# A change to a kernel

A Trainium2 kernel in raw Bass. Each change is traced through the code before it is run; then its result is given, and at the end why.

## The inputs

From the reference program:

~~~python
D_MODEL = 1024
BATCH = 1
SEQ = 1024
DEPTH = 1
POOL_WINDOWS = (2, 4, 8, 16)
N_POOL_GROUPS = len(POOL_WINDOWS)
POOL_WIDTH = D_MODEL
POOL_GROUP = POOL_WIDTH // N_POOL_GROUPS
HEAD_DIM = 64
N_Q_HEADS = D_MODEL // HEAD_DIM
N_KV_HEADS = 2
GQA_GROUP = N_Q_HEADS // N_KV_HEADS
WINDOW = 128
BLOCK = 128
ROPE_DIM = HEAD_DIM // 4
ROPE_THETA = 500000.0
Q_WIDTH = N_Q_HEADS * HEAD_DIM
KV_WIDTH = N_KV_HEADS * HEAD_DIM
D_FF = 2816
CONV_WIDTH = 3
EPS = 1e-6
IN_WIDTH = POOL_WIDTH + Q_WIDTH + 2 * KV_WIDTH + 2 * D_MODEL
DEPTH_2 = 2
CTX_LEN = 256
GRID_W = 64
Q_BLOCK = 128
ROPE_THETA_2 = 10000.0
NORM_EPS = 1e-6
N_MIXERS = 2
GQA_HEADS = 16
GQA_KV_HEADS = 4
GQA_GROUP_2 = GQA_HEADS // GQA_KV_HEADS
GQA_HEAD_DIM = 64
GQA_WIDTH = GQA_HEADS * GQA_HEAD_DIM
GQA_KV_WIDTH = GQA_KV_HEADS * GQA_HEAD_DIM
GQA_IN_COLS = 2 * GQA_KV_WIDTH + 2 * GQA_WIDTH
GQA_CTX_COLS = 2 * GQA_KV_WIDTH
MLA_HEADS = 16
MLA_NOPE = 64
MLA_ROPE = 32
MLA_V = 64
MLA_Q_LORA = 384
def setup_inputs(seed=0):
    out = dict(first_inputs(seed))
    for name, value in second_inputs(seed + 1).items():
        if name != "x":
            out[name + "_2"] = value
    return out
def setup_inputs(seed=0):
    import zlib
    import numpy as np
    out = dict(_drawn_inputs(seed))
    spreads = {}
    factors = {'b_gate': 2.956,
     'q_norm': 8.0,
     'k_norm': 8.0,
     'sinks': 8.0,
     'conv_b': 4.179,
     'ctx_2': 8.0,
     'c_ctx_2': 4.734,
     'l0_b_mod_2': 8.0,
     'l0_norm_2': 8.0,
     'l0_q_norm_2': 8.0,
     'l0_k_norm_2': 8.0,
     'l1_b_mod_2': 8.0,
     'l1_norm_2': 8.0,
     'l1_kv_a_norm_2': 8.0,
     'l1_q_a_norm_2': 8.0,
     'l1_w_q_b_2': 5.495,
     'l1_q_norm_2': 8.0,
     'l1_k_nope_norm_2': 8.0,
     'l1_k_rope_norm_2': 8.0}
    for name, (base, spread) in spreads.items():
        noise = np.random.default_rng([zlib.crc32(name.encode()), seed]).standard_normal(out[name].shape)
        drawn = base * np.exp(spread * noise) if base else spread * noise
        out[name] = __import__('jax').numpy.asarray(drawn.astype(out[name].dtype))
    for name, factor in factors.items():
        out[name] = (out[name] * factor).astype(out[name].dtype)
    return out
~~~

## The kernel

This version passes the check below. Parts that the changes do not touch are left out, as marked.

~~~python
from contextlib import ExitStack
import numpy as np
import concourse.bass as bass
from concourse import mybir
F32 = mybir.dt.float32
R32 = mybir.dt.float32r
I32 = mybir.dt.int32
ALU = mybir.AluOpType
ACT = mybir.ActivationFunctionType
AX = mybir.AxisListType
P = 128
D = 1024
KT = D // P
S = 1024
CTX = 256
N = S + CTX
C = 512
# ... lines 18 to 26 left out
CHUNKS_ALL = [(0, C), (C, C), (S, CTX)]
# ... lines 28 to 76 left out
def mixed_program(nc, A, out):
    ctx = ExitStack()
    with ctx:
        def sem(name):
            return ctx.enter_context(nc.semaphore(name))
# ... lines 82 to 100 left out
        blocks = base.sb("blocks", [P, P], R32)
        zero = base.sb("zero", [P, 1])
        PBX = ctx.enter_context(nc.psum_tensor("PBX", [P, 3 * C], F32))
        PB = [PBX[:, b * C:b * C + C] for b in range(3)]
        PMX = ctx.enter_context(nc.psum_tensor("PMX", [P, 3 * C], F32))
        PD = [ctx.enter_context(nc.psum_tensor(f"PD{b}", [P, C], F32)) for b in range(2)]
        BANK = [PB[0][:, :], PB[1][:, :], PB[2][:, :], PMX[:, 0:C], PMX[:, C:2 * C], PMX[:, 2 * C:3 * C]]
        SIDE = [PD[0][:, :], PD[1][:, :]]
        def vec(name, k=0, rows=P):
            at = VEC_AT[name] + k
            return VEC[0:rows, at:at + 1]
# ... lines 112 to 150 left out
        def split_panel(pool, st, s, pair, used, idx):
            pool.wait_ge(w_loaded[s], pair * 16 + 16)
# ... lines 153 to 157 left out
            pool.tensor_tensor(w_lo[s][:, 0:st.cols], w_stage[s][:, 0:st.cols],
                               w_hi[s][:, 0:st.cols].bitcast(F32), ALU.subtract).then_inc(w_split, 1)
        def split_hi(act, st, s, pair, used, idx, cols=None):
            cols = st.cols if cols is None else cols
            act.wait_ge(w_loaded[s], pair * 16 + 16)
# ... lines 163 to 165 left out
        def split_lo(dve, st, s, idx, cols=None):
            cols = st.cols if cols is None else cols
            dve.wait_ge(w_hi_done, idx + (st.p0 + 1))
            dve.tensor_tensor(w_lo[s][:, 0:cols], w_stage[s][:, 0:cols], w_hi[s][:, 0:cols].bitcast(F32),
                              ALU.subtract).then_inc(w_split, 1)
# ... lines 171 to 181 left out
        def split_stream(pool, st, norm=None):
# ... lines 183 to 199 left out
        def ring_sp(sp, st, beside=None):
# ... lines 201 to 218 left out
        def project(pe, st, chunks, HH, HL, banks, kt=KT, ready=None, beside=None, first=None, sums=None, tail=None):
# ... lines 220 to 281 left out
        def add_residual(dve, st, chunks, banks, gate=None, beside=None, to=None):
            U = 2 * len(chunks)
            dve.wait_ge(unit_evac, EVAC_CREDIT + st.u0)
            def body(i, last):
                for u in range(U):
# ... lines 287 to 290 left out
                    ps = BANK[u % banks][:, 0:n]
                    if gate is None:
                        dve.tensor_tensor(x, ps, x, ALU.add).then_inc(unit_evac, 1)
# ... lines 294 to 303 left out
        def setup_sp(sp):
            for k in range(KT):
                sp.dma_start(X0[:, k, 0:C], A["x"][:, k, 0:C]).then_inc(x_loaded[0], 16)
            sp.dma_start(VEC[:, :], A["vec"]).then_inc(vec_loaded, 16)
# ... lines 308 to 346 left out
        def mods_finish(dve, l):
# ... lines 348 to 353 left out
            dve.scalar_tensor_tensor(out=MOD_A[l][:, :, :], in0=MOD[:, 24 * l + 8:24 * l + 16, :], scalar=1.0,
                                     in1=g, op0=ALU.add, op1=ALU.mult).then_inc(mod_params, 1)
            dve.wait_ge(mod_params, l + 1)
        norm_sems = [sem(f"norm_{x}") for x in ("squares", "sum", "rsqrt", "scaled", "hi", "lo")]
        norms_before = [0, 0]
        class Norm:
            def __init__(self, name, scope, chunks, gain, shift, HH, HL, src, first=0, kt=KT, dim=D, ring=4):
# ... lines 361 to 366 left out
                self.sq, self.acc, self.rs, self.t, self.hi, self.lo = norm_sems
# ... lines 368 to 370 left out
            def act(self, act, loaded=None):
                kt = self.kt
                act.preload_act_table_set(LN_EXP)
                def square(ci, k):
# ... lines 375 to 378 left out
                    if j >= self.RING:
                        act.wait_ge(self.acc, self.j0 + j - self.RING + 1)
                    act.activation(self.SQ[j % self.RING][:, 0:n], self.src[:, self.first + k, o:o + n], ACT.Square)\
                       .then_inc(self.sq, 1)
                for k in range(kt):
                    square(0, k)
                for ci, (o, n) in enumerate(self.chunks):
# ... lines 386 to 388 left out
                    act.wait_ge(self.acc, self.j0 + (ci + 1) * kt)
                    if ci >= 2:
                        act.wait_ge(self.t, self.j0 + (ci - 1) * kt)
                    r = self.RS[ci % 2][:, 0:n]
                    act.activation(r, SIDE[ci % 2][:, 0:n], ACT.Ln, bias=EPS, scale=1.0 / self.dim).then_inc(self.rs, 1)
                    act.wait_ge(self.rs, 2 * (self.c0 + ci) + 1)
                    act.activation(r, r, ACT.Exp, scale=-0.5).then_inc(self.rs, 1)
                    for k in range(kt):
                        j = ci * kt + k
                        act.wait_ge(self.t, self.j0 + j + 1)
# ... lines 399 to 402 left out
            def pe(self, pe):
                for ci, (o, n) in enumerate(self.chunks):
                    if ci >= 2:
                        pe.wait_ge(self.rs, 2 * (self.c0 + ci) - 2)
                    elif ci == 0 and self.c0:
                        pe.wait_ge(self.rs, 2 * self.c0)
                    for k in range(self.kt):
                        j = ci * self.kt + k
                        pe.wait_ge(self.sq, self.j0 + j + 1)
                        pe.matmul(SIDE[ci % 2][:, 0:n], ones[:, :].bitcast(F32), self.SQ[j % self.RING][:, 0:n],
                                  start=(k == 0), stop=(k == self.kt - 1)).then_inc(self.acc, 1)
            def ready(self, pe):
                return lambda c, k: pe.wait_ge(self.lo, self.j0 + c * self.kt + k + 1)
            def dve(self, dve):
                for ci, (o, n) in enumerate(self.chunks):
                    dve.wait_ge(self.rs, 2 * (self.c0 + ci) + 2)
                    def low(k):
                        j = ci * self.kt + k
                        dve.wait_ge(self.hi, self.j0 + j + 1)
                        dve.scalar_tensor_tensor(out=self.HL[:, k, o:o + n], in0=self.T[j % 2][:, 0:n],
                                                 scalar=self.shift(k, ci), in1=self.HH[:, k, o:o + n].bitcast(F32),
                                                 op0=ALU.add, op1=ALU.subtract).then_inc(self.lo, 1)
                    for k in range(self.kt):
                        j = ci * self.kt + k
                        if j >= 2:
                            dve.wait_ge(self.lo, self.j0 + j - 1)
                        elif self.j0:
                            dve.wait_ge(self.lo, self.j0)
                        dve.scalar_tensor_tensor(out=self.T[j % 2][:, 0:n], in0=self.src[:, self.first + k, o:o + n],
                                                 scalar=self.gain(k, ci), in1=self.RS[ci % 2][:, 0:n],
                                                 op0=ALU.mult, op1=ALU.mult).then_inc(self.t, 1)
# ... lines 434 to 436 left out
        ahead_sems = [sem(f"ahead_{x}") for x in ("squares", "added", "sums", "rsqrt", "scaled", "hi", "lo")]
        ahead_before = [0, 0, 1]
        class NormAhead:
            def __init__(self, st, chunks, gain, shift, T):
# ... lines 441 to 444 left out
                self.sq, self.acc, self.sum, self.rs, self.t, self.hi, self.lo = ahead_sems
# ... lines 446 to 451 left out
            def act_squares(self, act):
                U, upp = 2 * self.nch, self.st.upp
                def square(i, u):
# ... lines 455 to 459 left out
                    act.activation(SQ[u % 2][:, 0:n], X[:, bass.ds(i * 2 + s, 1), o:o + n].rearrange("p o n -> p (o n)"),
                                   ACT.Square).then_inc(self.sq, 1)
# ... lines 462 to 474 left out
            def pool_add(self, pool, i, s, x):
# ... lines 476 to 478 left out
                pool.wait_ge(self.sq, i * U + (self.j0 + u + 1))
                pool.wait_ge(self.acc, i * U + (self.a0 + u + 1))
                pool.tensor_tensor(ACC[:, o:o + n], ACC[:, o:o + n], SQ[u % 2][:, 0:n], ALU.add).then_inc(self.acc, 1)
            def pe_sum(self, pe, c):
                o, n = self.chunks[c]
                if c == 2:
                    pe.wait_ge(self.rs, 2 * self.c0 + 2)
                pe.wait_ge(self.acc, self.a0 + 1 + (KT - 1) * self.nch + self.order.index(c) + 1)
                pe.matmul(SIDE[c % 2][:, 0:n], ones[:, :].bitcast(F32), ACC[:, o:o + n], start=True, stop=True).then_inc(self.sum, 1)
            def act_rsqrt(self, act, c):
# ... lines 489 to 491 left out
                act.activation(r, SIDE[c % 2][:, 0:n], ACT.Ln, bias=EPS, scale=1.0 / D).then_inc(self.rs, 1)
                act.wait_ge(self.rs, 2 * (self.c0 + c) + 1)
                act.activation(r, r, ACT.Exp, scale=-0.5).then_inc(self.rs, 1)
# ... lines 495 to 504 left out
            def ready(self, pe):
                return lambda c, k: pe.wait_ge(self.lo, self.j0 + c * KT + k + 1)
            def dve(self, dve):
                for c, (o, n) in enumerate(self.chunks):
                    dve.wait_ge(self.rs, 2 * (self.c0 + c) + 2)
                    def low(k):
                        j = self.j0 + c * KT + k
                        dve.wait_ge(self.hi, j + 1)
                        dve.scalar_tensor_tensor(out=self.HL[:, k, o:o + n], in0=self.T[k % 2][:, 0:n],
                                                 scalar=self.shift(k, c), in1=self.HH[:, k, o:o + n].bitcast(F32),
                                                 op0=ALU.add, op1=ALU.subtract).then_inc(self.lo, 1)
                    for k in range(KT):
# ... lines 517 to 519 left out
                        dve.scalar_tensor_tensor(out=self.T[k % 2][:, 0:n], in0=X[:, k, o:o + n], scalar=self.gain(k, c),
                                                 in1=ACC[:, o:o + n], op0=ALU.mult, op1=ALU.mult).then_inc(self.t, 1)
# ... lines 522 to 556 left out
        def pool_pe(pe):
            project(pe, STREAM["u"], CHUNKS_X, HH, HL, 4, ready=norm1.ready(pe), first="together")
            st = STREAM["pool"]
            for g in range(4):
# ... lines 561 to 563 left out
                for m in range(2):
                    for c, (o, n) in enumerate(CHUNKS_X):
                        u = g * 4 + m * 2 + c
                        unit_begin(pe, st.u0 + u, 4)
                        for k in range(2):
                            w = slice(k * 256 + m * P, k * 256 + m * P + P)
                            mm = split3(pe, BANK[u % 4], w_hi[s][:, w], w_lo[s][:, w],
                                        POOLH[:, 2 * g + k, o:o + n], POOLL[:, 2 * g + k, o:o + n], k == 0, k == 1)
                        mm.then_inc(units_done, 1)
        def pool_act(act):
            st, sp_ = STREAM["u"], STREAM["pool"]
            def mixed(u):
                act.wait_ge(units_done, sp_.u0 + u + 1)
                tile = u // 2
                act.activation(MIX[:, tile, (u % 2) * C:(u % 2) * C + C], BANK[u % 4], ACT.Copy,
                               scale=vec("pool_scale", tile)).then_inc(unit_evac, 1)
            for j in range(8):
                if j:
                    act.wait_ge(pool_res, j)
                for c in range(2):
                    u = 2 * j + c
                    act.wait_ge(units_done, st.u0 + u + 1)
                    act.activation(UP[:, PAD + c * C:PAD + c * C + C], BANK[u % 4], ACT.Copy).then_inc(unit_evac, 1)
# ... lines 587 to 596 left out
        def pool_dve(dve):
# ... lines 598 to 602 left out
            for j in range(8):
# ... lines 604 to 614 left out
                dve.tensor_tensor(src[:, PAD:2 * PAD], src[:, PAD:2 * PAD], CORR[:, g * PAD:(g + 1) * PAD], ALU.mult)\
# ... lines 616 to 619 left out
                dve.scalar_tensor_tensor(out=res[:, PAD:], in0=src[:, PAD:], scalar=1.0 / WINDOWS[g], in1=UP[:, PAD:],
                                         op0=ALU.mult, op1=ALU.subtract).then_inc(pool_res, 1)
                dve.wait_ge(pool_hi, j + 1)
                dve.tensor_tensor(POOLL[:, j, :], res[:, PAD:], POOLH[:, j, :].bitcast(F32), ALU.subtract)\
                   .then_inc(pool_lo, 1)
                dve.wait_ge(pool_lo, j + 1)
        class HeadBuffers:
            def __init__(self, name, scope):
                def two(what, dt=F32):
                    return [scope.sb(f"{name}_{what}{b}", [P, C], dt) for b in range(2)]
                self.ZG, self.SQ, self.RS = two("zg"), two("sq"), two("rs")
                self.QH, self.QL = two("qh", R32), two("ql", R32)
                self.ZS, self.T1 = scope.sb(f"{name}_zs", [P, C]), scope.sb(f"{name}_t1", [P, C])
        head_sems = [sem(f"heads_{x}") for x in ("squares", "mean", "rsqrt", "link", "split", "stored0", "stored1")]
        heads_before = [0, 0]
        class Heads:
            def __init__(self, units, bufs, rows, dim, gain, sums, tables, mask, evacuated=None):
                self.evacuated = unit_evac if evacuated is None else evacuated
                self.b, self.rows, self.dim, self.gain, self.sums = bufs, rows, dim, gain, sums
                self.tables, self.mask = tables, mask
                self.links = 6 if tables else 2
                (self.sq, self.mean, self.rs, self.link, self.split, *self.stored) = head_sems
                self.j0, self.l0 = heads_before
                heads_before[0] += units
                heads_before[1] += units * self.links
            def act_raw(self, act, j, b, ps, n):
                act.wait_ge(self.split, j + (self.j0 + 1))
# ... lines 647 to 652 stand in the diff
                act.activation(r, SIDE[b][0:self.rows, 0:n], ACT.Ln, bias=EPS, scale=1.0 / self.dim).then_inc(self.rs, 1)
                act.wait_ge(self.rs, j * 2 + (2 * self.j0 + 1))
                act.activation(r, r, ACT.Exp, scale=-0.5).then_inc(self.rs, 1)
            def dve_finish(self, dve, evac, j, b, o, n, pair):
                r, B = self.rows, self.b
                zg, zs, t1 = B.ZG[b][0:r, 0:n], B.ZS[0:r, 0:n], B.T1[0:r, 0:n]
                step = [0]
                def link(ins):
                    step[0] += 1
                    ins.then_inc(self.link, 1)
                    dve.wait_ge(self.link, j * self.links + (self.l0 + step[0]))
                dve.wait_ge(self.evacuated, evac)
                dve.wait_ge(self.split, j + (self.j0 + 2))
                if self.tables:
                    cos, sin = self.tables
                    dve.tensor_tensor(t1, zg, cos[0:r, o:o + n], ALU.mult).then_inc(self.link, 1)
                    step[0] += 1
                    link(dve.stream_shuffle(zs, zg, self.mask))
                    link(dve.tensor_tensor(zs, zs, sin[0:r, o:o + n], ALU.mult))
                    link(dve.tensor_tensor(t1, t1, zs, ALU.add))
                dve.wait_ge(self.rs, j * 2 + (2 * self.j0 + 2))
                link(dve.tensor_tensor(t1, t1 if self.tables else zg, B.RS[b][0:r, 0:n], ALU.mult))
                dve.wait_ge(self.stored[b], pair * 32 + (16 * self.j0 + 32))
                link(dve.tensor_copy(B.QH[b][0:r, 0:n], t1))
                dve.tensor_tensor(B.QL[b][0:r, 0:n], t1, B.QH[b][0:r, 0:n].bitcast(F32), ALU.subtract)\
                   .then_inc(self.split, 1)
            def pe_mean(self, pe, j, b, n):
                pe.wait_ge(self.sq, j + (self.j0 + 1))
                r = self.rows
                pe.matmul(SIDE[b][0:r, 0:n], self.sums.bitcast(F32), self.b.SQ[b][0:r, 0:n], start=True, stop=True)\
                  .then_inc(self.mean, 1)
            def begin(self, dve):
                if self.j0:
                    return
                dve.sem_inc(self.split, 2)
                for b in range(2):
                    dve.sem_inc(self.stored[b], 32)
            def sp_store(self, sp, j, b, dst_hi, dst_lo, rows, n):
                sp.wait_ge(self.split, j + (self.j0 + 3))
                sp.dma_start(dst_hi, self.b.QH[b][rows, 0:n].bitcast(F32)).then_inc(self.stored[b], 16)
                sp.dma_start(dst_lo, self.b.QL[b][rows, 0:n].bitcast(F32)).then_inc(self.stored[b], 16)
        def body_units(st, chunks, per_panel=1):
            return [(s, m, c, o, n) for s in range(2) for m in range(per_panel) for c, (o, n) in enumerate(chunks)]
        def lagged(eng, st, U, begin, finish, finish_first=False, after=None):
# ... lines 697 to 708 left out
        def heads_act(act, hd, st, chunks, banks, per_panel=1):
# ... lines 710 to 712 left out
            def begin(i, u):
                n = units[u][4]
                act.wait_ge(units_done, i * U + (st.u0 + u + 1))
                hd.act_raw(act, i * U + u, u % 2, BANK[u % banks][0:hd.rows, 0:n], n)
            lagged(act, st, U, begin, lambda i, u: hd.act_scale(act, i * U + u, u % 2, units[u][4]), finish_first=True,
                   after=lambda i, last, s: next_hi(act, st, i, last, s))
        def heads_dve(dve, hd, st, chunks, per_panel=1):
# ... lines 720 to 722 left out
            def body(i, last):
                for u in range(U):
                    if (u + 1) % (U // 2) == 0:
                        next_lo(dve, st, i, last, 2 * u // U)
                    hd.dve_finish(dve, i * U + (EVAC_CREDIT + st.u0 + u + 1), i * U + u, u % 2, units[u][3], units[u][4],
                                  i * (U // 2) + u // 2)
            pairs(dve, st.panels // 2, body)
        def heads_pe(pe, hd, st, chunks, banks, HH, HL, kt=KT, per_panel=1, width=P, ready=None):
            units = body_units(st, chunks, per_panel)
            U = len(units)
            def products(i, u):
# ... lines 734 to 737 left out
                ps = BANK[u % banks][0:width, 0:n]
# ... lines 739 to 746 left out
        def heads_sp(sp, hd, st, chunks, stores, per_panel=1):
            units = body_units(st, chunks, per_panel)
            U = len(units)
            def body(i, last):
                load_next(sp, st, i, last)
                for u, (s, m, c, o, n) in enumerate(units):
                    rows, hi, lo = stores(i, s, m, o, n)
# ... lines 754 to 756 left out
            for b in range(2):
                sp.wait_ge(hd.stored[b], 32 + 16 * (hd.j0 + total))
        class Values:
            def __init__(self, name, scope, width):
# ... lines 761 to 763 left out
                self.hi, self.stored = sem(f"{name}_hi"), [sem(f"{name}_stored{b}") for b in range(2)]
            def units(self, tiles, panels):
                return [(s, t) for s in range(panels) for t in range(tiles)]
            def pe(self, pe, st, first, panels, tiles, u_first, HH, HL, kt, banks):
                for j, (s, t) in enumerate(self.units(tiles, panels)):
# ... lines 769 to 772 left out
                    ps = BANK[(u_first + j) % banks][:, 0:self.width]
# ... lines 774 to 779 left out
            def act(self, act, st, panels, tiles, u_first, banks):
                for j, _ in enumerate(self.units(tiles, panels)):
                    act.wait_ge(units_done, st.u0 + u_first + j + 1)
                    if j >= 2:
                        act.wait_ge(self.stored[j % 2], 32 * (j // 2))
                    act.activation(self.VH[j % 2][:, :], BANK[(u_first + j) % banks][:, 0:self.width], ACT.Copy).then_inc(self.hi, 1)
            def dve(self, dve, st, panels, tiles, u_first, banks):
                for j, _ in enumerate(self.units(tiles, panels)):
                    dve.wait_ge(self.hi, j + 1)
                    dve.tensor_tensor(self.VL[j % 2][:, :], BANK[(u_first + j) % banks][:, 0:self.width],
                                      self.VH[j % 2][:, :].bitcast(F32), ALU.subtract).then_inc(unit_evac, 1)
            def sp(self, sp, st, panels, tiles, u_first):
                for j, (s, t) in enumerate(self.units(tiles, panels)):
                    sp.wait_ge(unit_evac, EVAC_CREDIT + st.u0 + u_first + j + 1)
                    for d, v in ((vh_d, self.VH), (vl_d, self.VL)):
                        sp.dma_start(d[t, :, s * self.width:(s + 1) * self.width], v[j % 2][:, :].bitcast(F32))\
                          .then_inc(self.stored[j % 2], 16)
                n = tiles * panels
                for b in range(2):
                    sp.wait_ge(self.stored[b], 32 * ((n + 1 - b) // 2))
        q1 = Scope()
        hb1 = HeadBuffers("heads1", q1)
# ... lines 802 to 809 left out
        def rope1_dve(dve):
            count = [0]
            def link(ins):
# ... lines 813 to 834 left out
        def rope1_sign(dve):
            dve.wait_ge(rope_sin, 2)
            dve.tensor_scalar(SIN1[:, :], SIN1[:, :], vec("sin_sign"), None, ALU.mult).then_inc(rope_link, 1)
# ... lines 838 to 848 left out
        def kv1_sp(sp):
# ... lines 850 to 854 left out
            for b in range(2):
                sp.wait_ge(heads_k1.stored[b], 32 + 16 * (heads_k1.j0 + 2))
# ... lines 857 to 884 left out
        B = P
# ... lines 886 to 917 left out
        SQ = [x_scope.sb(f"norm_sq{b}", [P, C], side="right") for b in range(2)]
# ... lines 919 to 943 left out
        def swa_sp(sp):
# ... lines 945 to 966 left out
            def load_panel(j):
                nxt, idx = (GATES, j) if j < GATES.panels else (GATES.next, j - GATES.panels)
                sp.wait_ge(w_split, SPLIT_CREDIT + GATES.p0 + j - 1)
                sp.dma_start(w_stage[j % 2][:, :], panel_src(nxt, idx)).then_inc(w_loaded[j % 2], 16)
# ... lines 971 to 1091 left out
        def swa_act(act):
            act.preload_act_table_set(LN_EXP)
            sc = 64 ** -0.5
            def gate(m):
# ... lines 1096 to 1099 left out
                act.activation(z, z, ACT.Exp, scale=-1.0).then_inc(a1["gate_link"], 1)
# ... lines 1101 to 1105 left out
                act.activation(dst, z, ACT.Exp, scale=-1.0).then_inc(a1["gate"], 1)
            def row(K):
# ... lines 1108 to 1115 left out
                act.activation(swa_Q2[q][64:65, :, t * B:(t + 1) * B], bc[64:65], ACT.Copy).then_inc(a1["link"], 1)
                es = swa_ES[(K // 2) % 4][64:128, K % 2]
                for h in range(2):
                    at = VEC_AT["sinks"] + 2 * p + h
                    act.activation(es[:, h, :], bc[64:128, h, :], ACT.Exp, scale=sc, bias=VEC[64:128, at:at + 1])\
                       .then_inc(a1["row"] if h else a1["link"], 1)
            def probs(K):
# ... lines 1123 to 1127 left out
                act.activation(swa_PF[K % 2][:, :, 0:m], s, ACT.Exp, scale=sc).then_inc(a1["exp"], 1)
# ... lines 1129 to 1132 left out
            def rden(f):
# ... lines 1134 to 1138 left out
                act.activation(swa_RD[0:64], swa_RD[0:64], ACT.Exp, scale=-1.0).then_inc(a1["rden"], 1)
# ... lines 1140 to 1159 left out
        def swa_pool(pool):
# ... lines 1161 to 1165 left out
            def panel_lo(j):
                pool.wait_ge(w_hi_done, GATES.p0 + j + 1)
                pool.tensor_tensor(w_lo[j % 2][:, :], w_stage[j % 2][:, :], w_hi[j % 2][:, :].bitcast(F32),
                                   ALU.subtract).then_inc(w_split, 1)
# ... lines 1170 to 1174 left out
            for K in range(STEPS):
# ... lines 1176 to 1180 left out
                pool.tensor_tensor(swa_PL[K % 4][:, :, 0:m], swa_PF[K % 2][:, :, 0:m],
                                   swa_PH[K % 4][:, :, 0:m].bitcast(F32), ALU.subtract).then_inc(a1["lo"], 1)
# ... lines 1183 to 1370 left out
        def ffn_act(act):
            act.wait_ge(conv_pad, 2)
            for g, (f0, nf) in enumerate(FFN_GROUPS):
                st = STREAM[f"up{g}"]
                act.wait_ge(unit_evac, EVAC_CREDIT + st.u0)
                with act.Fori(0, nf) as i:
                    for u in range(4):
# ... lines 1378 to 1381 left out
                        act.activation(CU[s][:, 2 + c * C:2 + c * C + C], BANK[u], ACT.Copy).then_inc(unit_evac, 1)
# ... lines 1383 to 1386 left out
        def ffn_dve(dve):
# ... lines 1388 to 1391 left out
            for g, (f0, nf) in enumerate(FFN_GROUPS):
                st = STREAM[f"up{g}"]
                with dve.Fori(0, nf) as i:
                    for s in range(2):
# ... lines 1396 to 1401 left out
                        dve.tensor_scalar(y, CU[s][:, 2:2 + S], w(2), VEC[:, bass.ds(i + (VEC_AT["conv_b"] + col), 1)],
                                          ALU.mult, ALU.add).then_inc(conv_step, 1)
                        for j in (1, 0):
                            dve.wait_ge(conv_step, i * 6 + (6 * f0 + CR_CONV + 3 * s + 2 - j))
                            dve.scalar_tensor_tensor(out=y, in0=CU[s][:, j:j + S], scalar=w(j), in1=y,
                                                     op0=ALU.mult, op1=ALU.add).then_inc(conv_step, 1)
# ... lines 1408 to 1410 left out
                    dve.tensor_tensor(h, CY[0][:, :], CY[1][:, :], ALU.mult).then_inc(hidden, 1)
                    dve.wait_ge(hidden, i * 3 + (3 * f0 + CR_HID + 1))
                    dve.tensor_tensor(CY[1][:, :], CY[0][:, :], CY[1][:, :], ALU.mult).then_inc(hidden, 1)
                    dve.wait_ge(hidden, i * 3 + (3 * f0 + CR_HID + 2))
                    dve.tensor_tensor(l, CY[1][:, :], h.bitcast(F32), ALU.subtract).then_inc(hidden, 1)
# ... lines 1416 to 1420 left out
        class SiluGates:
# ... lines 1422 to 1434 left out
            def act(self, act):
                if not self.before:
                    for u in range(self.U):
                        act.sem_inc(self.stored[u], 16)
                with act.Fori(0, self.st.panels // 2) as i:
                    for u in range(self.U):
                        n = self.chunks[u % len(self.chunks)][1]
                        act.wait_ge(units_done, i * self.U + (self.st.u0 + u + 1))
                        act.wait_ge(self.stored[u], i * 16 + (self.before + 16))
                        act.activation(self.G[u][:, 0:n], BANK[u % self.banks][:, 0:n], ACT.Silu).then_inc(unit_evac, 1)
            def sp(self, sp):
                def body(i, last):
                    load_next(sp, self.st, i, last)
                    for u in range(self.U):
# ... lines 1449 to 1451 left out
                        sp.dma_start(gate_d[bass.ds(i * 2 + (self.st.first + s), 1), :, o:o + n].rearrange("o p n -> (o p) n"),
                                     self.G[u][:, 0:n]).then_inc(self.stored[u], 16)
                pairs(sp, self.st.panels // 2, body)
                for u in range(self.U):
                    sp.wait_ge(self.stored[u], self.before + 16 * (self.st.panels // 2 + 1))
# ... lines 1457 to 1462 left out
        class Attention:
# ... lines 1464 to 1579 left out
            def pe(self, pe):
# ... lines 1581 to 1586 left out
                def maxima(i, q, c, t, tile, first_of_head, head, MX=PMX, free=CR_R):
# ... lines 1588 to 1591 left out
                    pe.wait_ge(self.red, i * (2 * self.NT) + (tile + free))
# ... lines 1593 to 1646 left out
            def act(self, act):
# ... lines 1648 to 1666 left out
                def rden(i, k):
# ... lines 1668 to 1674 left out
                    act.activation(self.RD[:, 0:n], self.RD[:, 0:n], ACT.Exp, scale=-1.0).then_inc(self.rden, 1)
# ... lines 1676 to 1682 left out
            def low(self, eng, i, k):
                n = self.chunks[self.steps[k][1]][1]
                eng.wait_ge(self.hi, i * self.SB + (k + 1))
                eng.tensor_tensor(self.PL[k % 4][:, 0:n], self.PF[k % 4][:, 0:n], self.PH[k % 4][:, 0:n].bitcast(F32),
                                  ALU.subtract).then_inc(self.lo_dve if self.dve_lo(k) else self.lo_pool, 1)
# ... lines 1688 to 1694 left out
            def dve(self, dve):
# ... lines 1696 to 1712 left out
                def final(i, k):
# ... lines 1714 to 1724 left out
                    dve.tensor_tensor(m, self.T[h, 0:n], self.G[h, o:o + n], ALU.mult).then_inc(self.fin, 1)
# ... lines 1726 to 1783 left out
        NT = N // P
# ... lines 1785 to 1787 left out
        def l0v_pe(pe):
            st = STREAM["l0_v"]
            pe.wait_ge(unit_evac, EVAC_CREDIT + st.u0)
            for group in (range(0, 3), range(3, 6), range(6, NT)):
                for half in range(2):
                    if group[0] == 0:
                        pe.wait_ge(w_split, SPLIT_CREDIT + st.p0 + half + 1)
                    for t in group:
# ... lines 1796 to 1798 left out
                        for k in range(4 * half, 4 * half + 4):
                            w = slice(k % 4 * 256, k % 4 * 256 + 256)
                            mm = split3(pe, BANK[t % 4][:, 0:256], LH[:, k, tok], LL[:, k, tok], w_hi[half][:, w],
# ... lines 1802 to 1804 left out
        def l0v_act(act):
            values0.act(act, STREAM["l0_v"], 1, NT, 0, 4)
        def l0v_dve(dve):
            values0.dve(dve, STREAM["l0_v"], 1, NT, 0, 4)
# ... lines 1809 to 1811 left out
        gqa = Attention("gqa", tmp, CHUNKS_ALL, (range(NT), range(NT), range(S // P, NT)), 64 ** -0.5, "gqa", MIX0, gqa_first)
# ... lines 1813 to 1832 left out
        def l0out_dve(dve):
# ... lines 1834 to 1840 left out
            add_residual(dve, STREAM["l0_out"], CHUNKS_ALL, 3, gate=l0_gate, beside=beside)
# ... lines 1842 to 1855 left out
        l1norm = NormAhead(STREAM["l0_out"], CHUNKS_ALL, *modulated(1),
# ... lines 1857 to 1865 left out
        tables1_loaded, kr_link, kr_stored = sem("tables1_loaded"), sem("kr_link"), sem("kr_stored")
        kr_sq, kr_sum, kr_rs = sem("kr_squares"), sem("kr_sum"), sem("kr_rsqrt")
        raw = Scope()
        RAW = raw.sb("lora_raw", [P, 5, N])
        no_shift = lambda k, c: zero[:, :]
        tmp = Scope()
        norm_qa = Norm("norm_qa", tmp, CHUNKS_X, lambda k, c: vec("l1_qa_gain", k), no_shift, QAH, QAL, RAW, 0, 3, 3 * P, 2)
        tmp.close()
        tmp = Scope()
        norm_kv = Norm("norm_kv", tmp, CHUNKS_ALL, lambda k, c: vec("l1_kv_gain", k), no_shift, KVH, KVL, RAW, 3, 2, 2 * P, 2)
        tmp.close()
# ... lines 1877 to 1885 stand in the diff
        VH = [tmp2.sb(f"l1v_hi{b}", [P, C], R32) for b in range(V_RING)]
        VL = [tmp2.sb(f"l1v_lo{b}", [P, C], R32) for b in range(V_RING)]
        v_stored = [sem(f"l1v_stored{b}") for b in range(V_RING)]
        tmp2.close()
        kva.close()
        early1 = Scope()
        mla_first = head_buffers("mla", early1, 0, "mla", S, "right")
        G1 = [tmp.sb(f"l1_gate{c}", [P, C]) for c in range(2)]
        g1_stored = [sem(f"l1_gate_stored{c}") for c in range(2)]
        tmp.close()
        lora.close()
        def load_panel(sp, st, idx):
            if idx >= st.panels:
                st, idx = st.next, idx - st.panels
            if st is None:
                return
            s = idx % 2
            cols = 576 if st.name == "l1_qg" and s == 0 else st.cols
            sp.wait_ge(w_split, SPLIT_CREDIT + st.p0 + idx - 1)
            sp.dma_start(w_stage[s][:, 0:cols], panel_src(st, idx)[:, 0:cols]).then_inc(w_loaded[s], 16)
# ... lines 1906 to 1910 left out
        def split_rest(pool, s, cols, idx):
            pool.wait_ge(w_hi_done, idx)
            pool.tensor_tensor(w_lo[s][:, 0:cols], w_stage[s][:, 0:cols], w_hi[s][:, 0:cols].bitcast(F32), ALU.subtract)\
                .then_inc(w_split, 1)
        def l1_pool(pool):
# ... lines 1916 to 1924 left out
            panel(knv, 2, 1024, v_done, 10)
            panel(knv, 3, 1024, kn_done, 12)
            panel(qg, 0, 576, v_done, 20)
            panel(qg, 1, 1024, kn_done, 24)
# ... lines 1929 to 1935 left out
        def l1a_sp(sp):
            st = STREAM["l1_a"]
            load_panel(sp, st, 2)
            load_panel(sp, st, 3)
            sp.wait_ge(x_parked, 16 * KT)
            sp.wait_ge(l1norm.t, l1norm.j0 + 3 * KT)
            for t in range(2):
                sp.dma_start(TAB1[t][:, :], A["tables"][2 + t, :, :]).then_inc(tables1_loaded, 16)
            for idx in range(4, 8):
                load_panel(sp, st, idx)
        L1A_UNITS = [(s, c) for s in range(6) for c in range(2 if s < 3 else 3)]
        def l1a_pe(pe):
            st = STREAM["l1_a"]
            def product(u, k):
                s, c = L1A_UNITS[u]
                o, n = CHUNKS_ALL[c]
                w = slice(k * P, (k + 1) * P)
                return split3(pe, BANK[u % 6][:, 0:n], w_hi[s % 2][:, w], w_lo[s % 2][:, w], EH[:, k, o:o + n], EL[:, k, o:o + n],
# ... lines 1954 to 1979 left out
        def l1a_act(act):
            st = STREAM["l1_a"]
            def evac(u):
                s, c = L1A_UNITS[u]
                o, n = CHUNKS_ALL[c]
                act.wait_ge(units_done, st.u0 + ((1, 3, 2, 4)[u] if u < 4 else u + 1))
                to = RAW[:, s, o:o + n] if s < 5 else KRAW[:, o:o + n]
                act.activation(to, BANK[u % 6][:, 0:n], ACT.Copy).then_inc(unit_evac, 1)
# ... lines 1988 to 1995 left out
            norm_kv.act(act)
            for u in range(12, 15):
                evac(u)
            act.wait_ge(unit_evac, EVAC_CREDIT + st.u0 + 15)
            act.wait_ge(l1norm.lo, l1norm.j0 + 3 * KT)
            act.activation(KRY[:, :], KRAW[:, :], ACT.Square).then_inc(kr_sq, 1)
        def l1a_dve(dve):
            dve.wait_ge(x_parked, 16 * KT)
# ... lines 2004 to 2009 stand in the diff
            def value(j):
                h, t = divmod(j, NT)
                if t == 0:
                    pe.wait_ge(w_split, SPLIT_CREDIT + st.p0 + 2 * h + 1)
                if h == 0 and t % 4 == 0:
                    pe.wait_ge(norm_kv.lo, norm_kv.j0 + 2 * (t // 4 + 1))
                if j == 0:
                    pe.wait_ge(unit_evac, EVAC_CREDIT + STREAM["l1_a"].u0 + 12)
                if j >= 3:
                    pe.wait_ge(v_evac, j - 2)
                tok = slice(t * P, (t + 1) * P)
                for k in range(2):
                    w = slice(k * C, (k + 1) * C)
                    mm = split3(pe, BANK[3 + j % 3], KVH[:, k, tok], KVL[:, k, tok], w_hi[0][:, w], w_lo[0][:, w], k == 0, k == 1)
                mm.then_inc(v_done, 1)
            def key(j):
                h, x = divmod(j, 12)
                m, c = divmod(x, 3)
                o, n = CHUNKS_ALL[c]
                if x == 0:
                    pe.wait_ge(w_split, SPLIT_CREDIT + st.p0 + 2 * h + 2)
# ... lines 2031 to 2037 stand in the diff
                                KVH[:, k, o:o + n], KVL[:, k, o:o + n], k == 0, k == 1)
# ... lines 2039 to 2044 stand in the diff
            pe.wait_ge(norm_kv.rs, 2 * (norm_kv.c0 + 3))
            pe.wait_ge(unit_evac, EVAC_CREDIT + STREAM["l1_a"].u0 + 15)
            for c, (o, n) in enumerate(CHUNKS_ALL):
# ... lines 2048 to 2058 stand in the diff
            act.preload_act_table_set(LN_EXP)
            def value(j):
                act.wait_ge(v_done, j + 1)
                if j >= V_RING:
                    act.wait_ge(v_stored[j % V_RING], 32 * (j // V_RING))
                act.activation(VH[j % V_RING][:, :], BANK[3 + j % 3], ACT.Copy).then_inc(v_hi, 1)
# ... lines 2065 to 2072 stand in the diff
            for c, (o, n) in enumerate(CHUNKS_ALL):
                act.wait_ge(kr_sum, c + 1)
                act.activation(KRZ[:, o:o + n], KR_SUM[c][:, 0:n], ACT.Ln, bias=EPS, scale=1.0 / P).then_inc(kr_rs, 1)
            for c, (o, n) in enumerate(CHUNKS_ALL):
                act.wait_ge(kr_rs, c + 1)
# ... lines 2078 to 2110 stand in the diff
            if 1 <= step <= 6:
                dve.wait_ge(kr_link, step)
            if step == 0:
                dve.scalar_tensor_tensor(out=y, in0=KRAW[r, :], scalar=VEC[r, VEC_AT["l1_kr_gain"]:VEC_AT["l1_kr_gain"] + 1],
                                         in1=z, op0=ALU.mult, op1=ALU.mult).then_inc(kr_link, 1)
            elif step == 1:
                dve.stream_shuffle(z, y, MASK_MLA).then_inc(kr_link, 1)
            elif step == 2:
                dve.tensor_tensor(z, z, TAB1[1][r, :], ALU.mult).then_inc(kr_link, 1)
            elif step == 3:
                dve.tensor_tensor(y, y, TAB1[0][r, :], ALU.mult).then_inc(kr_link, 1)
            elif step == 4:
                dve.tensor_tensor(y, y, z, ALU.add).then_inc(kr_link, 1)
            elif step == 5:
                dve.tensor_copy(h, y).then_inc(kr_link, 1)
            elif step == 6:
                dve.tensor_tensor(KRL[r, :].bitcast(R32), y, h.bitcast(F32), ALU.subtract).then_inc(kr_link, 1)
        def knv_sp(sp):
            st = STREAM["l1_knv"]
            def value(j):
                h, t = divmod(j, NT)
                sp.wait_ge(v_evac, j + 1)
                for d, v in ((vh_d, VH), (vl_d, VL)):
                    sp.dma_start(d[t, :, h * C:(h + 1) * C], v[j % V_RING][:, :].bitcast(F32)).then_inc(v_stored[j % V_RING], 16)
            def key(j):
                h, x = divmod(j, 12)
                m, c = divmod(x, 3)
                o, n = CHUNKS_ALL[c]
                r = slice(h * 512 + m * P, h * 512 + m * P + P)
                heads_kn.sp_store(sp, j, j % 2, kh_d[r, o:o + n], kl_d[r, o:o + n], slice(0, P), n)
            load_panel(sp, st, 2)
            load_panel(sp, st, 3)
# ... lines 2143 to 2155 stand in the diff
                    sp.dma_start(krl_d, KRL[64:96, :]).then_inc(kr_stored, 16)
            sp.wait_ge(kr_stored, 32)
            for b in range(V_RING):
                sp.wait_ge(v_stored[b], 32 * (2 * NT // V_RING))
            for b in range(2):
                sp.wait_ge(heads_kn.stored[b], 32 + 16 * (heads_kn.j0 + 24))
        def qg_sp(sp):
            st = STREAM["l1_qg"]
            mla.load_kv(sp, 0, 0)
            mla.const_sp(sp, 0)
            def body(i, last):
                if last:
                    for b in range(2):
                        sp.wait_ge(heads_ql.stored[b], 64 + 16 * heads_ql.j0)
                    mla.load_q(sp, 0, 0)
                for s in range(2):
                    if last:
                        load_panel(sp, st.next, s)
# ... lines 2174 to 2181 left out
                    heads_ql.sp_store(sp, i * 4 + u, u % 2, rows_of(qh_d, at, 96, o, n), rows_of(ql_d, at, 96, o, n),
                                      slice(0, 96), n)
                for c, (o, n) in enumerate(CHUNKS_X):
                    sp.wait_ge(unit_evac, i * 6 + (EVAC_CREDIT + st.u0 + 4 + c + 1))
                    sp.dma_start(gate_d[bass.ds(i, 1), :, o:o + n].rearrange("o p n -> (o p) n"), G1[c][:, :])\
                      .then_inc(g1_stored[c], 16)
            pairs(sp, 8, body)
            for b in range(2):
                sp.wait_ge(heads_ql.stored[b], 32 + 16 * (heads_ql.j0 + 32))
# ... lines 2191 to 2197 stand in the diff
                def head(u):
                    m, c = divmod(u, 2)
                    o, n = CHUNKS_X[c]
                    if u == 0:
                        pe.wait_ge(w_split, i * 2 + (SPLIT_CREDIT + st.p0 + 1))
                    unit_begin(pe, i * 6 + (st.u0 + u), 6)
                    for k in range(3):
                        at = m * 288 + k * 96
                        mm = split3(pe, BANK[u][0:96, 0:n], w_hi[0][:, at:at + 96], w_lo[0][:, at:at + 96],
                                    QAH[:, k, o:o + n], QAL[:, k, o:o + n], k == 0, k == 2)
                    mm.then_inc(units_done, 1)
                def gate(first, last_):
                    for x in range(first, last_):
# ... lines 2211 to 2217 left out
                        mm = split3(pe, BANK[4 + c], w_hi[1][:, w], w_lo[1][:, w], EH[:, k, o:o + n], EL[:, k, o:o + n],
# ... lines 2219 to 2249 left out
        def qg_act(act):
# ... lines 2251 to 2253 left out
            def body(i, last):
                act.preload_act_table_set(LN_EXP)
                for u in range(4):
                    act.wait_ge(units_done, i * 6 + (st.u0 + ((1, 2, 3, 4) if last else (1, 2, 3, 5))[u]))
                    heads_ql.act_raw(act, i * 4 + u, u % 2, BANK[u][0:96, :], C)
# ... lines 2259 to 2261 left out
                for c in range(2):
                    act.wait_ge(units_done, i * 6 + (st.u0 + ((5, 6) if last else (4, 6))[c]))
                    act.wait_ge(g1_stored[c], i * 16 + 16)
                    act.activation(G1[c][:, :], BANK[4 + c], ACT.Silu).then_inc(unit_evac, 1)
# ... lines 2266 to 2553 left out
def _layout(a):
# ... lines 2555 to 2577 left out
    l0, l1 = a["l0_w_in_2"], a["l1_w_in_2"]
# ... lines 2579 to 2621 left out
~~~

## The check

Each version is built for the chip and then run in the instruction-level simulator with its race detector on. The run must end, and the outputs must be finite and agree with the reference within bounds. A version can fail by a data race, a semaphore race, a deadlock, NaN or inf, wrong values, a read of memory that it has not written, or a refusal by the build. The simulator fills memory that was never written with NaN and refuses most reads of bytes that still belong to an earlier tile.

## Change 1, to the kernel above

~~~diff
--- before.py
+++ after.py
@@ -647,6 +647,25 @@
                 r = self.rows
                 act.activation(self.b.SQ[b][0:r, 0:n], ps, ACT.Square).then_inc(self.sq, 1)
                 act.activation(self.b.ZG[b][0:r, 0:n], ps, ACT.Copy, scale=self.gain).then_inc(self.evacuated, 1)
+            def scaled(self, j):
+                return self.l0 + 2 * j + 1
+            def act_square(self, act, j, b, ps, n):
+                if j < 2:
+                    act.wait_ge(self.split, j + (self.j0 + 1))
+                act.activation(self.b.SQ[b][0:self.rows, 0:n], ps, ACT.Square).then_inc(self.sq, 1)
+            def dve_scale_split(self, dve, ps, j, b, n, pair):
+                r, B = self.rows, self.b
+                t1 = B.T1[0:r, 0:n]
+                dve.wait_ge(self.split, j + (self.j0 + 2))
+                dve.wait_ge(self.rs, j * 2 + (2 * self.j0 + 2))
+                dve.scalar_tensor_tensor(out=t1, in0=ps, scalar=self.gain, in1=B.RS[b][0:r, 0:n], op0=ALU.mult, op1=ALU.mult)\
+                   .then_inc(self.link, 1)
+                dve.wait_ge(self.link, self.scaled(j))
+                dve.wait_ge(self.stored[b], pair * 32 + (16 * self.j0 + 32))
+                dve.tensor_copy(B.QH[b][0:r, 0:n], t1).then_inc(self.link, 1)
+                dve.wait_ge(self.link, self.scaled(j) + 1)
+                dve.tensor_tensor(B.QL[b][0:r, 0:n], t1, B.QH[b][0:r, 0:n].bitcast(F32), ALU.subtract)\
+                   .then_inc(self.split, 1)
             def act_scale(self, act, j, b, n):
                 act.wait_ge(self.mean, j + (self.j0 + 1))
                 r = self.b.RS[b][0:self.rows, 0:n]
@@ -1877,9 +1896,9 @@
         raw.close()
         MASK_MLA = [r ^ 8 for r in range(32)]
         tmp = Scope()
-        kn_done, kn_evac, v_done, v_hi, v_evac = [sem(f"l1_{x}") for x in ("kn_done", "kn_evac", "v_done", "v_hi", "v_evac")]
+        kn_done, v_done, v_hi, v_evac = [sem(f"l1_{x}") for x in ("kn_done", "v_done", "v_hi", "v_evac")]
         hb1 = HeadBuffers("heads_l1", tmp)
-        heads_kn = Heads(24, hb1, P, 64, vec("l1_kn_gain"), blocks[:, :], None, None, kn_evac)
+        heads_kn = Heads(24, hb1, P, 64, vec("l1_kn_gain"), blocks[:, :], None, None)
         heads_ql = Heads(32, hb1, 96, 96, vec("l1_q_gain", rows=96), ones[0:96, 0:96], TAB1, MASK_MLA)
         tmp2 = Scope()
         V_RING = 4
@@ -2004,6 +2023,10 @@
             norm_qa.dve(dve)
             norm_kv.dve(dve)
         KR_SUM = [SIDE[0], SIDE[1], BANK[0]]
+        VALUES_BESIDE = {x: (x + 8,) for x in range(2, 10)}
+        VALUES_BESIDE[11] = (18, 19)
+        def values_beside(x):
+            return VALUES_BESIDE[x] if x in VALUES_BESIDE else ()
         def knv_pe(pe):
             st = STREAM["l1_knv"]
             means = heads_kn.pe_mean
@@ -2031,7 +2054,7 @@
                 if j == 0:
                     pe.wait_ge(kr_rs, 6)
                 if j >= 3:
-                    pe.wait_ge(kn_evac, j - 2)
+                    pe.wait_ge(heads_kn.link, heads_kn.scaled(j - 3))
                 for k in range(2):
                     at = m * 2 * P + k * P
                     mm = split3(pe, BANK[j % 3][:, 0:n], w_hi[1][:, at:at + P], w_lo[1][:, at:at + P],
@@ -2039,6 +2062,8 @@
                 mm.then_inc(kn_done, 1)
                 if j:
                     means(pe, j - 1, (j - 1) % 2, CHUNKS_ALL[(j - 1) % 3][1])
+                for v in values_beside(j):
+                    value(v)
             for j in range(3):
                 value(j)
             pe.wait_ge(kr_sq, 1)
@@ -2048,11 +2073,7 @@
                 pe.matmul(KR_SUM[c][:, 0:n], ones[:, :].bitcast(F32), KRY[:, o:o + n], start=True, stop=True).then_inc(kr_sum, 1)
             for j in range(3, NT):
                 value(j)
-            for x in range(12):
-                key(x)
-                if x < NT:
-                    value(NT + x)
-            for x in range(12, 24):
+            for x in range(24):
                 key(x)
             means(pe, 23, 1, CTX)
         def knv_act(act):
@@ -2065,8 +2086,10 @@
             def key(j):
                 n = CHUNKS_ALL[j % 3][1]
                 act.wait_ge(kn_done, j + 1)
-                heads_kn.act_raw(act, j, j % 2, BANK[j % 3][:, 0:n], n)
+                heads_kn.act_square(act, j, j % 2, BANK[j % 3][:, 0:n], n)
             def scale(j):
+                if j >= 2:
+                    act.wait_ge(heads_kn.link, heads_kn.scaled(j - 2))
                 heads_kn.act_scale(act, j, j % 2, CHUNKS_ALL[j % 3][1])
             for j in range(3):
                 value(j)
@@ -2078,33 +2101,34 @@
                 act.activation(KRZ[:, o:o + n], KRZ[:, o:o + n], ACT.Exp, scale=-0.5).then_inc(kr_rs, 1)
             for j in range(3, NT):
                 value(j)
-            for x in range(12):
+            for x in range(24):
                 key(x)
-                if x < NT:
-                    value(NT + x)
-                scale(x)
-            for x in range(12, 24):
-                key(x)
-                scale(x)
+                if x:
+                    scale(x - 1)
+                for v in values_beside(x):
+                    value(v)
+            scale(23)
         def knv_dve(dve):
             def value(j):
                 dve.wait_ge(v_hi, j + 1)
                 dve.tensor_tensor(VL[j % V_RING][:, :], BANK[3 + j % 3], VH[j % V_RING][:, :].bitcast(F32), ALU.subtract)\
                    .then_inc(v_evac, 1)
             def key(j):
-                o, n = CHUNKS_ALL[j % 3]
-                heads_kn.dve_finish(dve, j + 1, j, j % 2, o, n, j // 2)
+                n = CHUNKS_ALL[j % 3][1]
+                heads_kn.dve_scale_split(dve, BANK[j % 3][:, 0:n], j, j % 2, n, j // 2)
             for j in range(NT):
                 value(j)
-            for x in range(12):
-                if x < NT:
-                    value(NT + x)
-                key(x)
-            dve.wait_ge(tables1_loaded, 32)
-            dve.wait_ge(kr_rs, 6)
-            for x in range(12, 24):
-                rotate_kr(dve, x - 12)
-                key(x)
+            for x in range(24):
+                if x:
+                    key(x - 1)
+                for v in values_beside(x):
+                    value(v)
+                if x == 11:
+                    dve.wait_ge(tables1_loaded, 32)
+                    dve.wait_ge(kr_rs, 6)
+                if x > 11:
+                    rotate_kr(dve, x - 12)
+            key(23)
         def rotate_kr(dve, step):
             r = slice(64, 96)
             y, z, h = KRY[r, :], KRZ[r, :], KRH[r, :]
@@ -2143,13 +2167,12 @@
             for j in range(NT):
                 value(j)
             load_panel(sp, st, 4)
-            for x in range(12):
-                if x < NT:
-                    value(NT + x)
+            for x in range(24):
+                for v in values_beside(x):
+                    value(v)
                 key(x)
-            load_panel(sp, st, 5)
-            for x in range(12, 24):
-                key(x)
+                if x == 12:
+                    load_panel(sp, st, 5)
                 if x == 18:
                     sp.wait_ge(kr_link, 7)
                     sp.dma_start(krh_d, KRH[64:96, :].bitcast(F32)).then_inc(kr_stored, 16)
@@ -2191,7 +2214,7 @@
                 sp.wait_ge(g1_stored[b], 16 * 9)
         def qg_pe(pe):
             st = STREAM["l1_qg"]
-            pe.wait_ge(kn_evac, 24)
+            pe.wait_ge(heads_kn.link, heads_kn.scaled(23))
             pe.wait_ge(v_evac, 2 * NT)
             pe.wait_ge(norm_qa.lo, norm_qa.j0 + 6)
             def body(i, last):
~~~

### Trace

1. Hunks in order.
 - `Heads` gains `scaled`, `act_square` and `dve_scale_split` (SQ, RS, T1, QH, QL, link, split).
 - `kn_evac` is deleted, and `heads_kn` gets default `evacuated`.
 - `VALUES_BESIDE` maps key steps to second-half values.
 - `knv_pe` waits on link for its key bank and interleaves values by the table.
 - `knv_act` squares only, adds a link wait, and scales one step late.
 - `knv_dve` finishes key x-1 at step x, straight from PSUM, and then rotates.
 - `knv_sp` follows the table, with panel 5 loaded after key 12.
 - `qg_pe` waits on link `scaled(23)`.

2. Link counts. `self.links = 6 if tables else 2` gives 2, and the tables are None. `dve_scale_split` increments link on the multiply and on the copy, so two per unit. Unit j starts at l0+2j, the multiply brings l0+2j+1 = `scaled(j)`, and the copy brings `scaled(j)+1`, on which DVE itself waits before QL. Unit 0 gives l0+1 and l0+2, unit 23 gives l0+47 and l0+48. `heads_before[1] += units * self.links` reserves 48, so `heads_ql` starts at the right base. Each wait is met by one increment only, all from DVE and each waited for in turn.

3. Value table. NT = 1280/128 = 10. Values 0 to 9 go before the keys. x = 2..9 give 10..17, and x = 11 gives 18 and 19. That is 20 values, each once and ascending, so `v_done, 20` and `pe.wait_ge(v_evac, 2 * NT)` are reached. All four queues use the same table.

4. Operands of the new multiply. `in0=ps` lies in PSUM, RS in SBUF, and gain is a [P,1] column of VEC. The Trainium skill's PSUM page allows one PSUM tensor input per VectorE instruction, and pointer scalars do not count. Only one tensor is in PSUM, T1 is fp32 in SBUF, and all start at partition 0. The arithmetic is ps·gain·rs, as before when ZG held ps·gain.

5. Is the key bank free when PE refills it? Key j uses `BANK[j % 3]`. At j = 3 PE waits `scaled(0)`: DVE has read bank 0. DVE read only after `rs` reached unit 0's Exp, ACT reached that after `mean`, and PE issued the mean after `sq`. So the ACT Square on that bank had completed before the DVE read, and both before PE's write. No two engines meet on the bank. At j = 23 the wait is `scaled(20)`, bank 2. Key 0 shares BANK[0] with `KR_SUM[2]`, and `pe.wait_ge(kr_rs, 6)` still stands.

6. SQ without the split wait for j >= 2. Square j overwrites SQ[j%2], read by mean j-2. ACT's order is key(x), then scale(x-1), so scale(j-2) ran at step j-1 and waited `self.mean, j-2+(j0+1)`. For j = 2, scale(0) at step 1 waits for mean 0. Units 0 and 1 keep the split wait.

7. RS without it. `scale(j)` writes RS[j%2], last read by multiply j-2. The new `act.wait_ge(heads_kn.link, heads_kn.scaled(j - 2))` orders that exactly. Exp follows Ln through the `rs` wait.

8. SIDE: could mean j overwrite a sum still being read by Ln j-2? ACT waits `rs` for Ln j-2 before its Exp, which precedes Square j in ACT's order, and PE's mean j waits for the completion of Square j. The read has ended by then. Mean 0 comes after key 1, past `kr_rs` 6, so KR_SUM in SIDE has been read too.

9. T1, QH and QL. `self.split, j + (self.j0 + 2)` with the credit of 2 means unit j-1's QL is done, so T1 may be overwritten. The `stored` wait, pair*32, stands before QH's write as in `dve_finish`; for j = 2 it means unit 0's two DMAs, 32 in full. QL follows it on the same engine.

10. Deadlock, by steps. At x = 1, PE does key 1 and mean 0; ACT does Square 1, then scale(0); DVE does key(0); SP, standing at key(0), is released. At a middle trip x = 8, PE waits `scaled(5)`, from DVE step 6, and then value(16) waits `v_evac` 14, from value 13 at DVE step 5. ACT's scale(7) needs mean 7, issued before PE's value, and `scaled(5)`. ACT's value(16) needs `v_stored[0]` 128, value 12, stored at SP step 4. DVE key(7) needs unit 5 stored, SP step 5, which needs DVE step 6. All point backwards. At x = 11, value 18 needs `v_evac` 16 and `v_stored[2]` 128 (value 14, SP step 6); value 19 needs 17 and value 15. At the end PE issues `means(pe, 23, 1, CTX)` after the loop, ACT ends in scale(23), and DVE in key(23).

11. Panels. value(10) waits for three splits; pool does panel 2 at `v_done` 10, reached before any key. Key 12 waits for four; pool does panel 3 at `kn_done` 12, and its load was issued before the loops. Panel qg 0 needs `v_done` 20, which PE reaches at step 11. SP's later `load_panel(sp, st, 5)` waits for panel 3's split, already forced by key 12. Part of `l1_pool` is left out; its printed thresholds still fit.

12. Value buffers. VH's reuse is gated by ACT's `v_stored`, VL's through `v_hi`, and banks 3 to 5 by `v_evac` j-2. The order of values within each queue is unchanged, so the indices agree.

13. Rotation. At x = 11 DVE waits for tables and `kr_rs`. Steps 0 to 6 run at x = 12..18, each behind `kr_link`. SP's wait for 7 stands after key(18), which needs DVE step 19, so it finds the count ready.

14. Hand-over to qg. PE waits `scaled(23)`: the readers of banks 0, 1 and 2 (units 21, 22, 23) are done. `act_raw` for `heads_ql` units 0 and 1 waits split for kn units 22 and 23, covering SQ and RS. ZG is unused by the keys now, and `heads_ql` writes it before it reads it.

15. Deleted name. `kn_evac` was used at its definition, the constructor, key's wait and `qg_pe`; all four printed uses are replaced. `heads_kn` no longer increments any evacuation semaphore, so `unit_evac` counts stay right.

16. Weighing. The riskiest new access is DVE's direct read of `BANK[j % 3]`, closed against ACT by `dve.wait_ge(self.rs, ...)` and against PE by the link wait. The removed split wait is replaced by the mean wait, `scaled(j - 2)` and the `rs` order. No fault was found, so the version is expected to pass.

Verdict before the run: it passes the check (chance of passing: 92 in 100).

### Result

The version passed the check. It also gave the right result on a Trainium2 chip.

## Why change 1 passed

A near version deadlocked:

~~~text
DeadlockException: Deadlock detected!
simulate(): machine quiescent with 46 timeline(s) still parked — deadlock:
  core 0 I-10416: parked on SemWait { wait: SyncWait { sync_type: semaphore, id: 146, ant_name: Some("heads_stored0"), wait_mode: sem_ge_imm, wait_value: Some(832), wait_reg: None }, receive_overhead_ns: 7 }
  core 0 I-1325: parked on SemWait { wait: SyncWait { sync_type: semaphore, id: 103, ant_name: Some("w_split"), wait_mode: sem_ge_imm, wait_value: Some(162), wait_reg: None }, receive_overhead_ns: 0 }
[cut]
~~~

From that version to this one:

~~~diff
--- before.py
+++ after.py
@@ -2168,9 +2168,10 @@
                 value(j)
             load_panel(sp, st, 4)
-            load_panel(sp, st, 5)
             for x in range(24):
                 for v in values_beside(x):
                     value(v)
                 key(x)
+                if x == 12:
+                    load_panel(sp, st, 5)
                 if x == 18:
                     sp.wait_ge(kr_link, 7)
~~~

The place that could most easily have broken is SP's preload of `load_panel(sp, st, 5)`. It waits `w_split` for `SPLIT_CREDIT + st.p0 + 4`, the same count as key 12's `SPLIT_CREDIT + st.p0 + 2 * h + 2` at h = 1, so panel 3 must be split. Pool splits it only at `panel(knv, 3, 1024, kn_done, 12)`, after PE has finished keys 0 to 11.

In the near version the load stood before the loop. SP parked there and issued none of the key stores. DVE's key 2 then waits for unit 0's two stores in `stored[0]`, its keys stop, PE cannot get through key 11, and `kn_done` 12 never comes: a cycle. The message fits: `w_split` at 162 is likely SP's load, and `heads_stored0` at 832 likely DVE's wait. Neither line names its engine, and 46 timelines were parked.

Here `if x == 12:` follows `key(x)`. The store of unit 12 needs its QL, which needs PE's key 12, so the wait is already met when SP reaches it. The rule is the code's: SP's waits block everything queued behind them.

The new PSUM read is kept safe by the `rs` wait before it and by `scaled(j - 3)` on PE. The chip run also gave the right result.

The trace in hindsight. The deciding step is 11, which says the load's wait is "already forced by key 12". It did not set out what an earlier place would cost; the near run shows that. Step 10's middle trip recounts right: value 16 needs `v_evac` 14 and `v_stored[0]` 128, and key 7 needs unit 5 stored.

One step is false. Step 13 puts rotation steps 0 to 6 "each behind `kr_link`", but `if 1 <= step <= 6` leaves step 0 out; what precedes it is `dve.wait_ge(kr_rs, 6)` and the tables wait. The conclusion stands.

Step 11 rested partly on `l1_pool`, of which some lines are left out. The passing run settles that doubt for the simulator, and the chip run agrees.

To carry over. When a change moves a panel preload in a queue that also issues stores, trace its wait back to the work that meets it, and check that this work needs no store queued behind the preload.
